# Two-layer transformer trunk with attention mixers and gated feed-forward blocks

A Trainium2 kernel in raw Bass, and a series of changes to it. Each change is traced through the code, then its result is given.

The kernel runs 1024 tokens of width 1024 through two layers, each a norm, a value/query/key projection, attention over four units, an output projection, and a SiLU-gated feed-forward block. The operands of the projections and of the feed-forward block are split into a high and a low float32r part: ACT copies the high part, DVE subtracts to get the low part, and PE forms three matmuls per product in PSUM. SP issues most of the loads into SBUF regions that several names share, such as `RG`, `RVB` and `QST`. Pool computes the inverse square roots of the norms and most of the low parts of the stacked queries and keys. The five engines run their own instruction streams, and only counting semaphores such as `wv_lo`, `ht_done` and `stack_lo` order them.

## The inputs

The reference program's inputs, by name, type and shape:

~~~text
x: float32 [1, 1024, 1024]
norm_mix: float32 [2, 1024]
norm_ffn: float32 [2, 1024]
ev_w_in: float32 [1, 1024, 2048]
ev_w_out: float32 [1, 1024, 1024]
ev_q_gain: float32 [1, 64]
ev_k_gain: float32 [1, 64]
ev_lambda_q1: float32 [1, 64]
ev_lambda_k1: float32 [1, 64]
ev_lambda_q2: float32 [1, 64]
ev_lambda_k2: float32 [1, 64]
ev_subln_gain: float32 [1, 128]
ev_pool_w: float32 [1, 4, 128, 128]
ev_pool_scale: float32 [1, 512]
od_w_in: float32 [1, 1024, 3072]
od_w_out: float32 [1, 1024, 1024]
od_conv_w: float32 [1, 3, 512]
od_q_gain: float32 [1, 64]
od_k_gain: float32 [1, 64]
ffn_w_gate: float32 [2, 1024, 2816]
ffn_w_up: float32 [2, 1024, 2816]
ffn_w_down: float32 [2, 2816, 1024]
~~~

## The kernel

This version passes the check below. Parts that the changes do not touch are left out, as marked.

~~~python
from contextlib import ExitStack
import numpy as np
import concourse.bass as bass
from concourse import mybir
F32 = mybir.dt.float32
F32R = mybir.dt.float32r
BF16 = mybir.dt.bfloat16
ALU = mybir.AluOpType
ACT = mybir.ActivationFunctionType
AX_X = mybir.AxisListType.X
P = 128
TOK = 1024
D = 1024
NT = TOK // P
KC = D // P
HALF = 512
FF = 2816
FC = FF // P
FG = FC // 2
EPS = 1e-6
MASKED = -1.0e30
HD = 64
UNITS = 4
POOL_W = (2, 4, 8, 16)
BRANCHES = ((128, 1), (512, 4), (2048, 16))
LAMBDA_INIT = 0.2
# ... lines 27 to 43 left out
    def __init__(self, eng, sem):
        self.eng, self.sem, self.n, self.reg = eng, sem, 0, 0
    def did(self, ins):
        ins.then_inc(self.sem, 1)
        self.n += 1
    def wait(self):
        self.eng.wait_ge(self.sem, self.reg + self.n if not isinstance(self.reg, int) else self.n)
    def link(self, ins):
        self.did(ins)
        self.wait()
def trunk(nc, a, out):
    ctx = ExitStack()
    with ctx:
        base = (nc.sbuf_base + 31) // 32 * 32
        names = {}
        def at(name, shape, dt, offset):
            size = int(np.prod(shape[1:])) * (2 if dt == BF16 else 4)
            names[name] = (offset, size)
            return nc.alloc_sbuf_tensor_at(name, shape, dt, offset=base + offset)
        KB = 1024
# ... lines 64 to 67 left out
        X = at("X", [P, NT, D], F32, oX)
        HH = at("HH", [P, KC, TOK], F32R, oHH)
        HL = at("HL", [P, KC, TOK], F32R, oHL)
# ... lines 71 to 74 left out
        Y = at("Y", [P, NT, HALF], F32, oA)
# ... lines 76 to 79 left out
        OUT_W = ((WOh, WOl), (WDh, WDl))
        U = at("U", [P, 4, TOK], F32, oB)
# ... lines 82 to 85 left out
        QK = at("QK", [P, 2 * UNITS, TOK], F32, oC)
        V = at("V", [P, NT, HALF], F32, oV)
        RG = at("RG", [P, 2, KC, P], F32, oRG)
        SQ = [at(f"SQ{b}", [P, HALF], F32, oRG + 2 * KB * b) for b in range(2)]
        QN = [at(f"QN{b}", [P, HALF], F32, oRG + 4 * KB + 2 * KB * b) for b in range(2)]
        QST = [at(f"QST{m}", [P, TOK], F32R, oRG + 4 * KB * m) for m in range(2)]
        RD = at("RD", [P, 2, D], F32, oRD)
        RV = at("RV", [P, 4, HALF], F32, oRD)
        RVB = at("RVB", [P, 4, HALF], F32, oRG)
        RVS = (RV, RVB)
        RQ = [at(f"RQ{b}", [P, 2, HALF], F32, oRD + 4 * KB * b) for b in range(2)]
        T0 = at("T0", [P, TOK], F32, oT)
        T1 = at("T1", [P, TOK], F32, oT + 4 * KB)
        DIST = at("DIST", [P, TOK], F32, oT)
        MASK = at("MASK", [P, TOK], F32, oT + 4 * KB)
        GB = at("GB", [P, D], F32, oK)
        JUNK = at("JUNK", [P, D], BF16, oK + 4 * KB)
        PW = at("PW", [P, 4, P], F32, oK + 4 * KB)
        IDN = at("IDN", [P, P], F32, oK + 6 * KB)
        so = [oK + 6 * KB + 512]
        def small(name, n):
            t = at(name, [P, n], F32, so[0])
            so[0] += (4 * n + 31) // 32 * 32
            return t
        K1 = [[at(f"K1{b}{m}", [P, TOK], F32R, oHH + 16 * KB * b + 4 * KB * m) for m in range(2)] for b in range(2)]
        K2 = [[at(f"K2{b}{m}", [P, TOK], F32R, oHH + 16 * KB * b + 8 * KB + 4 * KB * m) for m in range(2)] for b in range(2)]
        BIAS = [at(f"BIAS{m}", [P, TOK], F32, oHL + 4 * KB * m) for m in range(2)]
        PT = [at(f"PT{m}", [P, TOK], F32, oHL + 8 * KB + 4 * KB * m) for m in range(2)]
        PR = [[at(f"PR{m}{b}", [P, TOK], F32, oHL + 16 * KB + 8 * KB * m + 4 * KB * b) for b in range(2)] for m in range(2)]
        YJ = at("YJ", [P, P], F32, oHL + 12 * KB)
        SM = small("SM", 16 + 64)
        SSQ = small("SSQ", NT)
        MSQ = small("MSQ", NT)
        RST = small("RST", NT)
        QSS = small("QSS", 2 * 8)
        QMS = small("QMS", 2 * 8)
        QRS = small("QRS", 2 * 8)
        COLS = small("COLS", 21)
        GQ, CW, PSC, SUBG = COLS[:, 0:4], COLS[:, 4:16], COLS[:, 16:20], COLS[:, 20:21]
        EXPO = small("EXPO", 8)
        EPSP = small("EPSP", 8)
        NMX = small("NMX", 4)
        DEN = small("DEN", 4)
        RDN = small("RDN", 4)
        SCB = small("SCB", 2)
        YSS = small("YSS", 32)
        YRS = small("YRS", 32)
        LM = small("LM", 6)
        LV = at("LV", [P, 4, HD], F32, oV)
        LJ = at("LJ", [P, HD], F32, oV + 2 * KB)
        assert base + so[0] <= nc.sbuf_top, (base + so[0], nc.sbuf_top)
        PS = ctx.enter_context(nc.psum_tensor("PS", [P, 8 * HALF], F32))
        def bank(b, n=1):
            return PS[:, b * HALF:(b + n) * HALF]
        def sem(name):
            return ctx.enter_context(nc.semaphore(name))
        def sems(name, n=2):
            return [sem(f"{name}{i}") for i in range(n)]
        X_PARTS = ((0, 1), (1, 2), (2, 4), (4, 8))
        X_PART = [q for q, (t0, t1) in enumerate(X_PARTS) for _t in range(t0, t1)]
# ... lines 146 to 199 left out
        V_COL = (1024, 2560)
        QK_COL = (0, 1536)
        JOBS = ([1536 + P * j for j in range(4)],
                [o + P * j for j in range(4) for o in (512, 1024, 0)])
        OUT_ORDER = ((2, 3, 0, 1), (0, 1, 2, 3))
        OUT_BANKS = 2 * NT
        STACK = [(K1, 0, 0, TOK), (K1, 1, 0, TOK)] + [(QST, m, c0, c1) for c0, c1 in ((0, 256), (256, TOK)) for m in range(2)]
        STACK0 = [(into, m, c0, c1) for into, c0, c1 in ((K1, 0, HALF), (QST, 0, HALF), (K1, HALF, TOK), (QST, HALF, TOK))
                  for m in range(2)]
        STACKS = len(STACK)
        LAYER_STACKS = len(STACK0) + UNITS * STACKS
        def stacks_before(L, u):
            return LAYER_STACKS * L + len(STACK0) - STACKS + STACKS * u
        def halves(m):
            rows = (slice(0, HD), slice(HD, P))
            return rows[m], rows[1 - m]
        def stack(step, b, u):
            into, m, c0, c1 = step
            own, other = halves(m)
            dst = into[b][m] if into is K1 else into[m]
            row = UNITS + u if into is K1 else u
            return QK[own, row, c0:c1], dst[own, c0:c1], dst[other, c0:c1]
        TURNS = [(m, i, c) for i in range(NT) for m in range(2) for c in range(i // 4 + 1)]
        def turn_bank(L, m, i, c):
            return bank(4 + c) if L == 0 else bank(4 + TURNS.index((m, i, c)) % 3)
        def weighed(L, m, i):
            return bank(6 + i % 2)[:, 0:P] if L == 0 else bank(7)[:, 0:HD]
        def norm_banks(n, t):
            b = 2 * (t % 2) + (4 if n % 2 == 1 and t >= NT - 2 else 0)
            return bank(b, 2)
# ... lines 230 to 238 left out
        def _(sp):
            def gain(n):
                sp.dma_start(GB[:], gains[n].broadcast_to([P, D])).then_inc(gain_in[n], 16)
            xv = a["x"][0].rearrange("(t p) d -> p t d", p=P)
            def load_x(q):
                t0, t1 = X_PARTS[q]
                sp.dma_start(X[:, t0:t1, :], xv[:, t0:t1, :]).then_inc(x_in[q], 16)
# ... lines 246 to 248 left out
            for L in range(2):
                wi = w_in[L][0].rearrange("(k p) n -> p k n", p=P)
                for h in range(2):
                    if L == 1:
                        if h == 0:
                            sp.wait_ge(wd_lo[0], FG)
                        else:
                            sp.wait_ge(w_lo[0], FC)
                    sp.dma_start(RVS[h][:], wi[:, 4 * h:4 * h + 4, V_COL[L]:V_COL[L] + HALF]).then_inc(wv_raw[h], 16)
                    if L == 0 and h == 0:
                        load_x(2)
                if L == 0:
                    load_x(3)
                    for j, nm in enumerate(("ev_lambda_q1", "ev_lambda_k1", "ev_lambda_q2", "ev_lambda_k2")):
                        sp.dma_start(LV[:, j, :], a[nm].broadcast_to([P, HD])).then_inc(lam_in, 16)
                sp.wait_ge(wv_lo, 2 * L + 2)
                for j, col in enumerate(JOBS[L]):
                    if j >= 2:
                        sp.wait_ge(ja_lo[L], j - 1)
                    elif L == 1:
                        sp.wait_ge(w_lo[0], FC)
                    sp.dma_start(RG[:, j % 2], wi[:, :, col:col + P]).then_inc(ja_raw[L][j % 2], 16)
                sp.wait_ge(wv_lo, 2 * L + 2)
                for s in range(2):
                    for q in range(4):
# ... lines 274 to 278 left out
                sp.wait_ge(uc_done, 4) if L == 0 else sp.wait_ge(ja_free[1][2], 1 + 4)
                sp.dma_start(DIST[:], a["tables"][0]).then_inc(tab_in, 16)
                sp.dma_start(MASK[:], a["tables"][1 + L]).then_inc(tab_in, 16)
                if L == 0:
                    sp.wait_ge(sq_done, NT)
# ... lines 284 to 304 left out
                def load_gu(c):
                    sp.dma_start(RG[:, 0], wgv[:, :, bass.ds(c * P, P)]).then_inc(gu_raw[L], 16)
                    sp.dma_start(RG[:, 1], wuv[:, :, bass.ds(c * P, P)]).then_inc(gu_raw[L], 16)
                def load_gu_next(c):
                    sp.wait_ge(w_lo[L], c)
                    load_gu(c)
                def load_wd(g):
                    sp.wait_ge(wd_lo[L], g)
                    sp.dma_start(RD[:], wdv[bass.ds(g, 1)].rearrange("o p r n -> p (o r) n")).then_inc(wd_raw[L], 16)
# ... lines 314 to 342 left out
        def _(pool):
            nc.gpsimd.memset(IDN[:], 0.0).then_inc(idn_ok, 1)
            nc.gpsimd.memset(EXPO[:], -0.5).then_inc(idn_ok, 1)
            nc.gpsimd.memset(EPSP[:], P * EPS).then_inc(idn_ok, 1)
            pool.wait_ge(idn_ok, 3)
            nc.gpsimd.affine_select(out=IDN[:], in_=IDN[:], compare_op=ALU.not_equal, fill=1.0, base=0,
                                    pattern=[[-1, P]], channel_multiplier=1).then_inc(idn_ok, 1)
            def norm_power(n):
                for t in range(NT):
                    pool.wait_ge(ms_done, NT * n + t + 1)
                    nc.gpsimd.tensor_tensor(RST[:, t:t + 1], MSQ[:, t:t + 1], EXPO[:, 0:1], ALU.pow).then_inc(rs_done, 1)
            for L in range(2):
                norm_power(2 * L)
                with pool.Fori(0, NT) as i:
                    for b in range(2):
                        pool.wait_ge(qk_ms, 2 * NT * L + 2 * i + b + 1)
                        nc.gpsimd.tensor_tensor(QRS[:, 8 * b:8 * b + 8], QMS[:, 8 * b:8 * b + 8], EXPO[:, 0:8],
                                                ALU.pow).then_inc(qk_rs, 1)
                with pool.Fori(0, 2) as it:
                    for b in range(2):
                        for k in range(STACKS):
                            n = stacks_before(L, 2 * it + b + 1) + k
                            src, hi, lo = stack(STACK[k], 1 - b, 2 if b else 2 * it + 1)
                            pool.wait_ge(stack_hi, n + 1)
                            pool.wait_ge(stack_lo, n)
                            nc.gpsimd.tensor_tensor(lo, src, hi.bitcast(F32), ALU.subtract).then_inc(stack_lo, 1)
                        if L == 0:
                            g = 16 * it + 8 * b
                            sums = YSS[:, bass.ds(g, NT)]
                            pool.wait_ge(y_sq, g + NT)
                            pool.wait_ge(stack_lo, n + 1)
                            nc.gpsimd.tensor_tensor(sums, sums, EPSP[:], ALU.add).then_inc(y_ms, 1)
                            pool.wait_ge(y_ms, 2 * it + b + 1)
                            nc.gpsimd.tensor_tensor(YRS[:, bass.ds(g, NT)], sums, EXPO[:, 0:NT], ALU.pow).then_inc(y_rs, 1)
                            pool.wait_ge(y_rs, 2 * it + b + 1)
                norm_power(2 * L + 1)
        @block.tensor
        def _(pe):
            def mm3(dst, lh, ll, rh, rl, first, last):
                pe.matmul(dst, lh, rh, start=first, stop=False)
                pe.matmul(dst, lh, rl, start=False, stop=False)
                return pe.matmul(dst, ll, rh, start=False, stop=last)
            def columns(wh, wl, b0, halves=(0, 1), ks=range(KC)):
                for n in halves:
                    for k in ks:
                        ts = slice(HALF * n, HALF * n + HALF)
                        last = mm3(bank(b0 + n), wh[:, k, :], wl[:, k, :], HH[:, k, ts], HL[:, k, ts], k == 0, k == KC - 1)
                return last
            def norm_transpose(n, t):
                pe.wait_ge(hn_done, NT * n + t + 1)
                if n % 2 == 1 and t >= NT - 2:
                    pe.wait_ge(od_add[n // 2], 4 + 4 * OUT_BANKS)
                elif t >= 2:
                    pe.wait_ge(ht_done, NT * n + t - 1)
                src = (T0, T1)[t % 2]
                for k in range(KC):
                    last = pe.transpose(norm_banks(n, t)[:, P * k:P * k + P], src[:, P * k:P * k + P], IDN[:])
                last.then_inc(tp_done, 1)
            def value_tile(L, t):
                pe.wait_ge(ht_done, NT * (2 * L) + t + 1)
                if t >= 4:
                    pe.wait_ge(v_out, NT * L + t - 3)
                for k in range(KC):
                    if t == 0 and k % 4 == 0:
                        pe.wait_ge(wv_lo, 2 * L + k // 4 + 1)
                    wh, wl = WVh[k // 4][:, k % 4, :], WVl[k // 4][:, k % 4, :]
                    ts = slice(P * t, P * t + P)
                    last = mm3(bank(4 + t % 4), HH[:, k, ts], HL[:, k, ts], wh, wl, k == 0, k == KC - 1)
                last.then_inc(v_pe, 1)
            def down_tile(lh, ll, ck, wh, wl, t, n0, done, added):
                ts = slice(P * t, P * t + P)
# ... lines 414 to 420 left out
            def score(L, m, b, g, i):
                pe.wait_ge(s_mx[m][L], g + i + 1)
                keys = P * (i + 1)
                for c0 in range(0, keys, HALF):
                    c1 = min(keys, c0 + HALF)
                    q, dst = QST[m][:, P * i:P * i + P], PS[:, 1024 * m + c0:1024 * m + c1]
                    pe.matmul(dst, q, K1[b][m][:, c0:c1], start=True, stop=False)
                    last = pe.matmul(dst, q, K2[b][m][:, c0:c1], start=False, stop=True)
                last.then_inc(s_pe[m][L], 1)
# ... lines 430 to 464 left out
                    pe.sem_inc(f, 4)
                pe.sem_inc(bank_free[L], NT)
            pe.wait_ge(idn_ok, 4)
            for L in range(2):
                if L == 0:
                    for t in range(NT + 2):
                        if t < NT:
                            norm_transpose(0, t)
                        if t >= 2:
                            value_tile(0, t - 2)
                else:
                    pe.wait_ge(hid_lo[0], FC)
                    pe.wait_ge(wd_lo[0], FG)
                    pe.wait_ge(mul_ok[0], FC)
                    for t in range(NT + 2):
                        if t < NT:
# ... lines 481 to 487 left out
                    for t in range(2, NT):
                        value_tile(1, t)
                pe.wait_ge(ht_done, NT * (2 * L) + NT)
                pe.wait_ge(v_out, NT * L + NT)
                per, pairs = (2, 2) if L == 0 else (6, 3)
# ... lines 493 to 499 left out
                    def qk_turn(t):
                        pe.wait_ge(qk_n, 2 * NT * L + NT * s + t + 1)
                        for j in range(4):
                            last = pe.transpose(bank(t)[:, P * j:P * j + P], QN[t % 2][:, P * j:P * j + P], IDN[:])
                        last.then_inc(qk_tp, 1)
# ... lines 505 to 533 left out
                with pe.Fori(0, 2) as it:
                    for b in range(2):
# ... lines 536 to 538 left out
                        pe.wait_ge(staged[b], 64 * (2 * L + it) + 64)
                        pe.wait_ge(stack_lo, stacks + 4 if b else LAYER_STACKS * L + 4 + (LAYER_STACKS // 2 - 2) * it)
                        score(L, 0, b, g, 0)
                        score(L, 1, b, g, 0)
                        if L == 0:
                            score(0, 0, b, g, 1)
                        for i in range(NT):
                            if i == L:
                                pe.wait_ge(stack_lo, stacks + STACKS)
                            if i == 2 + L and b == 0:
                                pe.wait_ge(staged_rest, 64 * L + 64)
                            if L == 0:
                                if i < NT - 1:
                                    score(L, 1, b, g, i + 1)
                                if i > 0:
                                    weigh(L, 0, u, g, h, i - 1)
                                if i < NT - 2:
# ... lines 556 to 585 left out
                for m in range(L + 1):
                    pe.wait_ge(o_ok[m][L], 2 + 8 * UNITS)
                for g in range(4):
                    pair = OUT_ORDER[L][g]
# ... lines 590 to 598 left out
                        down_tile(HH, HL, 2 * pair, *OUT_W[g % 2], t, g * OUT_BANKS, od_pe[L], od_add[L])
                        if g == 0 and t in ((1, 3, 5, 7), (3, 7))[L]:
                            turn_y(t // 2 if L == 0 else 2 + t // 4)
                        if g == 3 and t >= 2:
                            norm_transpose(n, t - 2)
                n = 2 * L + 1
                def gate_up(c, p):
                    pe.wait_ge(w_lo[L], c + 1)
                    columns(WGh[p][:, 0], WGl[p][:, 0], 0)
                    columns(WGh[p][:, 1], WGl[p][:, 1], 2).then_inc(gu_pe[L], 1)
                def down_half(grp, s, s_mod):
                    if s_mod % 2 == 0:
                        pe.wait_ge(hid_lo[L], 2 * grp + 2)
                        pe.wait_ge(wd_lo[L], grp + 1)
                    wh, wl = (WOh, WOl) if isinstance(grp, int) and grp == FG - 1 else (WDh, WDl)
                    for t in range(4 * (s_mod % 2), 4 * (s_mod % 2) + 4):
                        down_tile(HIDh, HIDl, 2 * (s_mod // 2 % 2), wh, wl, t, grp * OUT_BANKS, fd_pe[L], fd_add[L])
                pe.wait_ge(w_lo[L], 1)
                pe.wait_ge(ht_done, NT * n + NT - 3)
                columns(WGh[0][:, 0], WGl[0][:, 0], 0, (0,))
                pe.wait_ge(ht_done, NT * n + NT - 2)
                columns(WGh[0][:, 1], WGl[0][:, 1], 2, (0,), range(KC // 2))
                norm_transpose(n, NT - 2)
                columns(WGh[0][:, 1], WGl[0][:, 1], 2, (0,), range(KC // 2, KC))
                norm_transpose(n, NT - 1)
                pe.wait_ge(w_lo[L], 2)
                pe.wait_ge(ht_done, NT * n + NT - 1)
                columns(WGh[1][:, 0], WGl[1][:, 0], 4, (0,))
                pe.wait_ge(ht_done, NT * n + NT)
                columns(WGh[0][:, 0], WGl[0][:, 0], 0, (1,))
                columns(WGh[0][:, 1], WGl[0][:, 1], 2, (1,)).then_inc(gu_pe[L], 1)
                columns(WGh[1][:, 0], WGl[1][:, 0], 4, (1,))
                columns(WGh[1][:, 1], WGl[1][:, 1], 6).then_inc(gu_pe[L], 1)
                with pe.Fori(0, 4) as i:
                    for s in range(4):
# ... lines 634 to 646 left out
        def _(act):
            act.dma_start(SM[:], a["small"]).then_inc(const_in, 16)
            act.dma_start(COLS[:], a["columns"]).then_inc(const_in, 16)
            def copy(dst, src, **kw):
                return nc.scalar.activation(dst, src, ACT.Copy, **kw)
            def norm_square(n, t):
                last_ready(act, n, t)
                if NT * n + t > 0:
                    act.wait_ge(sq_done, NT * n + t)
                nc.scalar.activation(JUNK[:], X[:, t, :], ACT.Square, accum_out=SSQ[:, t:t + 1]).then_inc(sq_done, 1)
            def norm_hi(n, t):
                act.wait_ge(tp_done, NT * n + t + 1)
                src = norm_banks(n, t).rearrange("p (k c) -> p k c", c=P)
                copy(HH[:, :, P * t:P * t + P], src).then_inc(hh_done, 1)
            def value_out(L, t):
                act.wait_ge(v_pe, NT * L + t + 1)
                copy(V[:, t, :], bank(4 + t % 4)).then_inc(v_out, 1)
            def split_v(L, h):
                act.wait_ge(wv_raw[h], 16 * (L + 1))
                if L == 1:
                    act.wait_ge(fd_pe[0], (FG - 1) * OUT_BANKS)
                copy(WVh[h][:], RVS[h][:]).then_inc(wv_hi, 1)
            def split_job(L, j):
                act.wait_ge(ja_raw[L][j % 2], 16 * (j // 2 + 1))
                if j >= 2:
                    act.wait_ge(ja_pe[L], j - 1)
                elif L == 1:
                    act.wait_ge(gu_pe[0], FC)
                copy(WGh[0][:, j % 2], RG[:, j % 2]).then_inc(ja_hi[L], 1)
            def split_qk(L, r):
                act.wait_ge(wq_raw[L][r % 2], 16 * (r // 2 + 1))
# ... lines 678 to 680 left out
                    act.wait_ge(qk_pe, 2 * NT * L + NT * ((r - 2) // 4 + 1))
                else:
                    act.wait_ge(wq_pe[L], 3 * ((r - 2) // 4) + (r - 2) % 4 + 1)
                copy(WQh[r % 2][:], RQ[r % 2][:]).then_inc(wq_hi, 1)
            for L in range(2):
                n = 2 * L
                for t in range(NT + 3):
                    if t >= 3:
                        norm_hi(n, t - 3)
                    if t < NT:
                        norm_square(n, t)
                    if t in ((0, 1), (3, NT))[L]:
                        split_v(L, t // NT if L else t)
                    if L == 0 and t == 6:
                        act.wait_ge(lam_sum, 2)
                        nc.scalar.activation(LM[:, 2:4], LM[:, 0:2], ACT.Exp).then_inc(lam_exp, 1)
                    if t in ((4, 6), (NT + 1, NT + 2))[L]:
                        split_job(L, (t - 4) // 2 if L == 0 else t - NT - 1)
                    if L == 0 and t >= 6:
                        value_out(0, t - 6)
                for t in range(NT - 3 if L == 0 else 0, NT):
                    value_out(L, t)
                jobs = len(JOBS[L])
                for j in range(jobs):
                    if j == jobs - 1:
                        split_qk(L, 0)
                    act.wait_ge(ja_pe[L], j + 1)
# ... lines 708 to 718 left out
                def qk_out(s, t):
                    act.wait_ge(qk_tp, 2 * NT * L + NT * s + t + 1)
                    dst = QK[:, 4 * s:4 * s + 4, P * t:P * t + P]
                    c = 2 * L + s
                    copy(dst, bank(t).rearrange("p (j c) -> p j c", c=P), scale=GQ[:, c:c + 1]).then_inc(bank_free[L], 1)
                def stack_high(step, b, u):
                    src, hi, _lo = stack(step, b, u)
                    copy(hi, src).then_inc(stack_hi, 1)
# ... lines 727 to 755 left out
                        def expo(m, i):
                            act.wait_ge(s_mx[m][L], g + i + 2)
                            c = m + 2 * (i % 2)
                            pr = PR[m][i % 2][:, 0:P * (i + 1)]
                            nc.scalar.activation(pr, pr, ACT.Exp, bias=NMX[:, c:c + 1], scale=-1.0,
                                                 accum_out=DEN[:, c:c + 1]).then_inc(s_ex[m][L], 1)
                        def turned(m, i):
                            act.wait_ge(t_pe[m][L], g + i + 3)
                            w = P * (i + 1) if L == 0 else min(HALF, P * (i + 1))
                            src = PS[:, 4 * HALF:4 * HALF + w] if L == 0 else turn_bank(1, m, i, 0)[:, 0:w]
                            copy(PT[m][:, 0:w], src).then_inc(t_ea[m][L], 1)
                        def scaled(i):
                            act.wait_ge(o_pe[0][0], g + i + 1)
                            c = 2 * (i % 2)
                            act.wait_ge(o_ok[0][0], g + i + 2)
                            nc.scalar.activation(YJ[:], weighed(0, 0, i), ACT.Square, scale=RDN[:, c:c + 1],
                                                 accum_out=YSS[:, bass.ds(g + i, 1)]).then_inc(y_sq, 1)
                            copy(Y[:, i, bass.ds((2 * it + b) * P, P)], weighed(0, 0, i), scale=RDN[:, c:c + 1]).then_inc(o_ok[0][0], 1)
# ... lines 774 to 799 left out
                        if L == 0:
                            turned(0, NT - 1)
                        for k in (4, 5):
                            stack_high(STACK[k], *following)
                        if L == 0:
                            scaled(NT - 1)
                def y_hi(j):
                    act.wait_ge(yt_pe, 4 * L + j + 1)
                    kw = dict(scale=SUBG[:, 0:1]) if L == 0 else {}
                    copy(HH[:, (0, 4)[L] + j, :], PS[:, 1024 * (j % 2):1024 * (j % 2) + 1024], **kw).then_inc(yt_hi, 1)
                def split_o(g):
                    act.wait_ge(wo_raw[L], 16 * (g + 1))
                    if g == 0:
                        for m in range(L + 1):
                            act.wait_ge(o_pe[m][L], 8 * UNITS)
                    elif g == 1:
                        act.wait_ge(uh_lo[L], 4)
                    else:
                        act.wait_ge(od_pe[L], (g - 1) * OUT_BANKS)
                    copy(OUT_W[g % 2][0][:], RD[:]).then_inc(wo_hi, 1)
                def u_hi(c):
                    copy(HH[:, (4, 0)[L] + c, :], U[:, c, :]).then_inc(uh_hi[L], 1)
                if L == 0:
                    act.wait_ge(mix_ok, 4)
                act.wait_ge(stack_hi, LAYER_STACKS * (L + 1) - 4)
                act.wait_ge(stack_lo, LAYER_STACKS * (L + 1) - 4)
                u_hi(0)
                u_hi(1)
                split_o(0)
                if L == 0:
                    u_hi(2)
                    u_hi(3)
                y_hi(0)
                y_hi(1)
                if L == 1:
# ... lines 835 to 842 left out
                def split_gu(c, p):
                    act.wait_ge(gu_raw[L], 32 * c + 32)
                    if isinstance(c, int) and c == 0:
                        act.wait_ge(yt_pe, 4 * L + 4)
                    elif isinstance(c, int) and c == 1:
                        act.wait_ge(od_pe[L], 3 * OUT_BANKS)
                    else:
                        act.wait_ge(gu_pe[L], c - 1)
                    copy(WGh[p][:], RG[:]).then_inc(w_hi[L], 1)
                def split_d(g):
                    act.wait_ge(wd_raw[L], 16 * g + 16)
                    last = isinstance(g, int) and g == FG - 1
                    if last:
                        act.wait_ge(gu_pe[L], FC)
                    elif isinstance(g, int) and g == 0:
                        act.wait_ge(od_pe[L], 4 * OUT_BANKS)
                    else:
                        act.wait_ge(fd_pe[L], g * OUT_BANKS)
                    copy((WOh if last else WDh)[:], RD[:]).then_inc(wd_hi[L], 1)
                def silu(c):
                    act.wait_ge(gu_pe[L], c + 1)
                    b = 4 if isinstance(c, int) and c == 1 else 0
                    if b:
                        act.wait_ge(mul_ok[L], 1)
                    nc.scalar.activation(T0[:], bank(b, 2), ACT.Silu).then_inc(silu_ok[L], 1)
                def hidden_hi(c, slot):
                    act.wait_ge(mul_ok[L], c + 1)
                    copy(HIDh[:, slot, :], T1[:]).then_inc(hid_hi[L], 1)
                split_gu(0, 0)
                for t in range(NT + 3):
                    if t >= 3:
                        norm_hi(n, t - 3)
                    if t < NT:
                        norm_square(n, t)
                    if t == NT:
                        split_gu(1, 1)
                split_d(0)
                for c in range(2):
                    silu(c)
                    hidden_hi(c, c)
                    split_gu(c + 2, c)
# ... lines 884 to 896 left out
        def _(dve):
            seq = Tally(dve, dve_seq)
            v = nc.vector
            def low(dst, src, hi):
                return v.tensor_tensor(dst, src, hi.bitcast(F32), ALU.subtract)
# ... lines 902 to 905 left out
            def lambda_sums():
                dve.wait_ge(lam_in, 64)
                for j in range(2):
                    v.tensor_tensor_reduce(out=LJ[:], in0=LV[:, 2 * j, :], in1=LV[:, 2 * j + 1, :], scale=1.0, scalar=0.0,
                                           op0=ALU.mult, op1=ALU.add, accum_out=LM[:, j:j + 1]).then_inc(lam_sum, 1)
                    dve.wait_ge(lam_sum, j + 1)
            def norm_mean(n, t):
                dve.wait_ge(sq_done, NT * n + t + 1)
                v.tensor_scalar(MSQ[:, t:t + 1], SSQ[:, t:t + 1], 1.0 / D, EPS, ALU.mult, ALU.add).then_inc(ms_done, 1)
            def norm_apply(n, t):
                dve.wait_ge(rs_done, NT * n + t + 1)
                if t == 0:
                    dve.wait_ge(gain_in[n], 16)
                if t >= 2:
                    dve.wait_ge(tp_done, NT * n + t - 1)
                last_ready(dve, n, t)
                v.scalar_tensor_tensor(out=(T0, T1)[t % 2][:], in0=X[:, t, :], scalar=RST[:, t:t + 1], in1=GB[:],
                                       op0=ALU.mult, op1=ALU.mult).then_inc(hn_done, 1)
            def norm_lo(n, t):
                dve.wait_ge(hh_done, NT * n + t + 1)
                cols = slice(P * t, P * t + P)
                src = norm_banks(n, t).rearrange("p (k c) -> p k c", c=P)
                low(HL[:, :, cols], src, HH[:, :, cols]).then_inc(ht_done, 1)
            def split_v(L, h):
                dve.wait_ge(wv_hi, 2 * L + h + 1)
                low(WVl[h][:], RVS[h][:], WVh[h][:]).then_inc(wv_lo, 1)
            def split_job(L, j):
                dve.wait_ge(ja_hi[L], j + 1)
                low(WGl[0][:, j % 2], RG[:, j % 2], WGh[0][:, j % 2]).then_inc(ja_lo[L], 1)
            def split_qk(L, r):
                dve.wait_ge(wq_hi, 8 * L + r + 1)
                low(WQl[r % 2][:], RQ[r % 2][:], WQh[r % 2][:]).then_inc(wq_lo, 1)
            def add(done, added, n, t, h):
                dve.wait_ge(done, n + 1)
                xs = X[:, t, HALF * h:HALF * h + HALF]
                v.tensor_tensor(xs, bank(4 + h + 2 * (t % 2)), xs, ALU.add).then_inc(added, 1)
            for L in range(2):
                n = 2 * L
                for t in range(NT + 3):
                    if t >= 3:
                        norm_lo(n, t - 3)
                    if L == 1 and t < NT:
                        if t == 0:
                            dve.wait_ge(fd_add[0], 4 + (FG - 1) * OUT_BANKS)
                        for h in range(2):
                            add(fd_pe[0], fd_add[0], (FG - 1) * OUT_BANKS + 2 * t + h, t, h)
                    if 1 <= t <= NT:
                        norm_apply(n, t - 1)
                    if t < NT:
                        norm_mean(n, t)
                    if t in ((1, 2), (3, NT))[L]:
                        split_v(L, t // NT if L else t - 1)
                    if t == 5 and L == 0:
                        lambda_sums()
                    if t in ((4, 6), (NT + 1, NT + 2))[L]:
                        split_job(L, (t - 4) // 2 if L == 0 else t - NT - 1)
                if L == 0:
                    dve.wait_ge(lam_exp, 1)
# ... lines 964 to 1003 left out
                def qk_stats(s, t):
                    b = t % 2
                    dve.wait_ge(qk_sq, 2 * NT * L + NT * s + t + 1)
                    seq.link(v.tensor_reduce(QSS[:, 8 * b:8 * b + 8], SQ[b][:].rearrange("p (g d) -> p g d", d=HD), AX_X, ALU.add))
                    v.tensor_scalar(QMS[:, 8 * b:8 * b + 8], QSS[:, 8 * b:8 * b + 8], 1.0 / HD, EPS, ALU.mult,
                                    ALU.add).then_inc(qk_ms, 1)
# ... lines 1010 to 1033 left out
                att = Tally(dve, att_seq[L])
                def bias(m, b, hd):
                    att.did(v.scalar_tensor_tensor(out=BIAS[m if L else b][:], in0=DIST[:], scalar=SM[:, bass.ds(hd + 8 * L, 1)],
                                                   in1=MASK[:], op0=ALU.mult, op1=ALU.add))
                dve.wait_ge(tab_in, 32 * L + 32)
                bias(0, 0, 0)
                qk_apply(1, NT - 1)
                for k, step in enumerate(STACK0):
                    src, hi, lo = stack(step, 0, 0)
                    if k == 4 and L == 1:
                        bias(1, 0, 1)
                    dve.wait_ge(stack_hi, LAYER_STACKS * L + k + 1)
                    if k > 0:
                        dve.wait_ge(stack_lo, LAYER_STACKS * L + k)
                    v.tensor_tensor(lo, src, hi.bitcast(F32), ALU.subtract).then_inc(stack_lo, 1)
                if L == 0:
                    for c in (1, 3):
                        dve.wait_ge(mx_pe, c + 1)
                        v.tensor_scalar(U[:, c, :], bank(2 * c, 2), PSC[:, c:c + 1], None, ALU.mult).then_inc(mix_ok, 1)
                per_iter = 2 * (1 + 8 * 2) if L == 0 else 2 * (2 + 16)
                before = att.n
                with dve.Fori(0, 2) as it:
                    att.reg = per_iter * it
                    for b in range(2):
                        u = 2 * it + b
                        g, h4 = 16 * it + 8 * b, 8 * it + 4 * b
                        def biased(m, i):
                            dve.wait_ge(s_pe[m][L], g + i + 1)
                            dve.wait_ge(t_pe[m][L], g + i + 1) if m <= L else None
                            dve.sem_inc(waited, 1)
                            keys, c = P * (i + 1), m + 2 * (i % 2)
# ... lines 1065 to 1068 left out
                        def turned(m, i):
                            if i >= 4:
                                dve.wait_ge(t_pe[m][L], g + i + 3)
                                w = P * (i + 1)
                                v.tensor_copy(PT[m][:, HALF:w], turn_bank(1, m, i, 1)[:, 0:w - HALF]).then_inc(t_ed[m][1], 1)
# ... lines 1074 to 1084 left out
                        def scaled(m, i):
                            c = m + 2 * (i % 2)
                            dve.wait_ge(s_ex[m][1], g + i + 1)
                            att.link(v.reciprocal(RDN[:, c:c + 1], DEN[:, c:c + 1]))
                            dve.wait_ge(o_pe[m][1], g + i + 1)
                            v.tensor_scalar(Y[:, i, bass.ds(u * P + HD * m, HD)], weighed(1, m, i), RDN[:, c:c + 1], None,
                                            ALU.mult).then_inc(o_ok[m][1], 1)
# ... lines 1092 to 1125 left out
                def y_lo(j):
                    dve.wait_ge(yt_hi, 4 * L + j + 1)
                    src, c = PS[:, 1024 * (j % 2):1024 * (j % 2) + 1024], (0, 4)[L] + j
                    if L == 0:
                        v.scalar_tensor_tensor(out=HL[:, c, :], in0=src, scalar=SUBG[:, 0:1], in1=HH[:, c, :].bitcast(F32),
                                               op0=ALU.mult, op1=ALU.subtract).then_inc(yt_lo, 1)
                    else:
                        low(HL[:, c, :], src, HH[:, c, :]).then_inc(yt_lo, 1)
                def split_o(g):
                    dve.wait_ge(wo_hi, 4 * L + g + 1)
                    low(OUT_W[g % 2][1][:], RD[:], OUT_W[g % 2][0][:]).then_inc(wo_lo, 1)
                n = 2 * L + 1
                def u_lo(c):
                    at_c = (4, 0)[L] + c
                    dve.wait_ge(uh_hi[L], c + 1)
                    low(HL[:, at_c, :], U[:, c, :], HH[:, at_c, :]).then_inc(uh_lo[L], 1)
                def add_tiles(t0, t1):
                    for t in range(t0, t1):
                        for h in range(2):
                            add(od_pe[L], od_add[L], 2 * t + h, t, h)
                if L == 0:
                    dve.wait_ge(mix_ok, 4)
                    dve.wait_ge(t_pe[0][0], 2 + 8 * UNITS)
                att.wait()
                u_lo(0)
                u_lo(1)
                split_o(0)
                if L == 0:
                    dve.wait_ge(y_rs, UNITS)
                    dve.wait_ge(o_ok[0][0], 2 + 8 * UNITS)
                    for t in range(NT):
                        ys = Y[:, t, :].rearrange("p (h d) -> p h d", d=P)
                        by = YRS[:].rearrange("p (h t) -> p h t", t=NT)[:, :, t:t + 1].broadcast_to([P, 4, P])
                        v.tensor_tensor(ys, ys, by, ALU.mult).then_inc(y_ok, 1)
                    u_lo(2)
                    add_tiles(0, 2)
# ... lines 1162 to 1189 left out
                def split_gu(c, p):
                    dve.wait_ge(w_hi[L], c + 1)
                    low(WGl[p][:], RG[:], WGh[p][:]).then_inc(w_lo[L], 1)
                def split_d(g):
                    dve.wait_ge(wd_hi[L], g + 1)
                    wh, wl = (WOh, WOl) if isinstance(g, int) and g == FG - 1 else (WDh, WDl)
                    low(wl[:], RD[:], wh[:]).then_inc(wd_lo[L], 1)
                def product(c):
                    dve.wait_ge(silu_ok[L], c + 1)
                    if not isinstance(c, int) or c > 0:
                        dve.wait_ge(hid_lo[L], c)
                    b = 6 if isinstance(c, int) and c == 1 else 2
                    v.tensor_tensor(T1[:], bank(b, 2), T0[:], ALU.mult).then_inc(mul_ok[L], 1)
                def hidden_lo(c, slot):
                    dve.wait_ge(hid_hi[L], c + 1)
                    low(HIDl[:, slot, :], T1[:], HIDh[:, slot, :]).then_inc(hid_lo[L], 1)
                split_gu(0, 0)
                for t in range(NT + 3):
                    if t >= 3:
                        norm_lo(n, t - 3)
                    if t < NT:
                        if t == 0:
                            dve.wait_ge(od_add[L], 4 + 3 * OUT_BANKS)
                        for h in range(2):
                            add(od_pe[L], od_add[L], 3 * OUT_BANKS + 2 * t + h, t, h)
                    if 1 <= t <= NT:
                        norm_apply(n, t - 1)
                    if t < NT:
                        norm_mean(n, t)
                    if t == NT:
                        split_gu(1, 1)
                split_d(0)
                for c in range(2):
                    product(c)
                    hidden_lo(c, c)
                    split_gu(c + 2, c)
# ... lines 1226 to 1248 left out
_INS = ["x", "norm_mix", "norm_ffn", "ev_w_in", "ev_w_out", "ev_lambda_q1", "ev_lambda_k1",
        "ev_lambda_q2", "ev_lambda_k2", "ev_pool_w", "od_w_in", "od_w_out",
        "ffn_w_gate", "ffn_w_up", "ffn_w_down"]
def columns_of(inputs):
    gains = [np.tile(np.asarray(inputs[n])[0], 2)[:, None] for n in ("ev_q_gain", "ev_k_gain", "od_q_gain", "od_k_gain")]
    taps = np.asarray(inputs["od_conv_w"])[0].reshape(12, P).T
    scale = np.asarray(inputs["ev_pool_scale"])[0].reshape(4, P).T
    return np.ascontiguousarray(np.concatenate(gains + [taps, scale, np.asarray(inputs["ev_subln_gain"]).T], axis=1))
def kernel(**inputs):
# ... lines 1258 to 1264 left out
    aps = {n[3:]: nc.dram_tensor(n, x.shape, mybir.dt.from_np(x.dtype), kind="ExternalInput").ap() for n, x in arrays.items()}
    out = nc.dram_tensor("out_x", (1, TOK, D), F32, kind="ExternalOutput").ap()
# ... lines 1267 to 1270 left out
~~~

## The check

Each version is built for the chip and then run in the instruction-level simulator with its race detector on. The run must end, and the outputs must be finite and agree with the reference within bounds. A version can fail by a data race (a PSUM bank conflict among them), a semaphore race, a deadlock, NaN or inf, wrong values, a read of memory that it has not written, or a refusal by the build. The simulator fills memory that was never written with NaN and refuses most reads of bytes that still belong to an earlier tile.

## Change 1, to the kernel above

~~~diff
--- before.py
+++ after.py
@@ -219,6 +219,7 @@
             dst = into[b][m] if into is K1 else into[m]
             row = UNITS + u if into is K1 else u
             return QK[own, row, c0:c1], dst[own, c0:c1], dst[other, c0:c1]
+        WV_LO = ((1, 2), (4, 6))
         TURNS = [(m, i, c) for i in range(NT) for m in range(2) for c in range(i // 4 + 1)]
         def turn_bank(L, m, i, c):
             return bank(4 + c) if L == 0 else bank(4 + TURNS.index((m, i, c)) % 3)
@@ -255,13 +256,12 @@
                         else:
                             sp.wait_ge(w_lo[0], FC)
                     sp.dma_start(RVS[h][:], wi[:, 4 * h:4 * h + 4, V_COL[L]:V_COL[L] + HALF]).then_inc(wv_raw[h], 16)
-                    if L == 0 and h == 0:
-                        load_x(2)
-                if L == 0:
+                if L == 0:
+                    load_x(2)
                     load_x(3)
                     for j, nm in enumerate(("ev_lambda_q1", "ev_lambda_k1", "ev_lambda_q2", "ev_lambda_k2")):
                         sp.dma_start(LV[:, j, :], a[nm].broadcast_to([P, HD])).then_inc(lam_in, 16)
-                sp.wait_ge(wv_lo, 2 * L + 2)
+                sp.wait_ge(wv_lo, WV_LO[L][1])
                 for j, col in enumerate(JOBS[L]):
                     if j >= 2:
                         sp.wait_ge(ja_lo[L], j - 1)
@@ -351,6 +351,12 @@
                 for t in range(NT):
                     pool.wait_ge(ms_done, NT * n + t + 1)
                     nc.gpsimd.tensor_tensor(RST[:, t:t + 1], MSQ[:, t:t + 1], EXPO[:, 0:1], ALU.pow).then_inc(rs_done, 1)
+                    if n == 2 and t in (1, 2, 4, 5):
+                        q = (1, 2, 4, 5).index(t)
+                        h, ks = q // 2, slice(2 * (q % 2), 2 * (q % 2) + 2)
+                        pool.wait_ge(wv_hi, 2 + h + 1)
+                        nc.gpsimd.tensor_tensor(WVl[h][:, ks, :], RVS[h][:, ks, :], WVh[h][:, ks, :].bitcast(F32),
+                                                ALU.subtract).then_inc(wv_lo, 1)
             for L in range(2):
                 norm_power(2 * L)
                 with pool.Fori(0, NT) as i:
@@ -404,7 +410,7 @@
                     pe.wait_ge(v_out, NT * L + t - 3)
                 for k in range(KC):
                     if t == 0 and k % 4 == 0:
-                        pe.wait_ge(wv_lo, 2 * L + k // 4 + 1)
+                        pe.wait_ge(wv_lo, WV_LO[L][k // 4])
                     wh, wl = WVh[k // 4][:, k % 4, :], WVl[k // 4][:, k % 4, :]
                     ts = slice(P * t, P * t + P)
                     last = mm3(bank(4 + t % 4), HH[:, k, ts], HL[:, k, ts], wh, wl, k == 0, k == KC - 1)
@@ -468,10 +474,10 @@
             for L in range(2):
                 if L == 0:
                     for t in range(NT + 2):
+                        if t >= 2:
+                            value_tile(0, t - 2)
                         if t < NT:
                             norm_transpose(0, t)
-                        if t >= 2:
-                            value_tile(0, t - 2)
                 else:
                     pe.wait_ge(hid_lo[0], FC)
                     pe.wait_ge(wd_lo[0], FG)
@@ -684,13 +690,17 @@
                 copy(WQh[r % 2][:], RQ[r % 2][:]).then_inc(wq_hi, 1)
             for L in range(2):
                 n = 2 * L
-                for t in range(NT + 3):
-                    if t >= 3:
-                        norm_hi(n, t - 3)
+                lag = 2 + L
+                for t in range(NT + lag):
+                    if t >= lag:
+                        norm_hi(n, t - lag)
+                    if L == 0 and t == 2:
+                        split_v(0, 0)
+                        split_v(0, 1)
                     if t < NT:
                         norm_square(n, t)
-                    if t in ((0, 1), (3, NT))[L]:
-                        split_v(L, t // NT if L else t)
+                    if L == 1 and t in (1, 4):
+                        split_v(1, t // 4)
                     if L == 0 and t == 6:
                         act.wait_ge(lam_sum, 2)
                         nc.scalar.activation(LM[:, 2:4], LM[:, 0:2], ACT.Exp).then_inc(lam_exp, 1)
@@ -698,7 +708,7 @@
                         split_job(L, (t - 4) // 2 if L == 0 else t - NT - 1)
                     if L == 0 and t >= 6:
                         value_out(0, t - 6)
-                for t in range(NT - 3 if L == 0 else 0, NT):
+                for t in range(NT - 4 if L == 0 else 0, NT):
                     value_out(L, t)
                 jobs = len(JOBS[L])
                 for j in range(jobs):
@@ -926,8 +936,8 @@
                 cols = slice(P * t, P * t + P)
                 src = norm_banks(n, t).rearrange("p (k c) -> p k c", c=P)
                 low(HL[:, :, cols], src, HH[:, :, cols]).then_inc(ht_done, 1)
-            def split_v(L, h):
-                dve.wait_ge(wv_hi, 2 * L + h + 1)
+            def split_v(h):
+                dve.wait_ge(wv_hi, h + 1)
                 low(WVl[h][:], RVS[h][:], WVh[h][:]).then_inc(wv_lo, 1)
             def split_job(L, j):
                 dve.wait_ge(ja_hi[L], j + 1)
@@ -942,7 +952,7 @@
             for L in range(2):
                 n = 2 * L
                 for t in range(NT + 3):
-                    if t >= 3:
+                    if L == 1 and t >= 3:
                         norm_lo(n, t - 3)
                     if L == 1 and t < NT:
                         if t == 0:
@@ -951,10 +961,13 @@
                             add(fd_pe[0], fd_add[0], (FG - 1) * OUT_BANKS + 2 * t + h, t, h)
                     if 1 <= t <= NT:
                         norm_apply(n, t - 1)
+                    if L == 0 and 2 <= t < NT + 2:
+                        norm_lo(0, t - 2)
+                    if L == 0 and t == 2:
+                        split_v(0)
+                        split_v(1)
                     if t < NT:
                         norm_mean(n, t)
-                    if t in ((1, 2), (3, NT))[L]:
-                        split_v(L, t // NT if L else t - 1)
                     if t == 5 and L == 0:
                         lambda_sums()
                     if t in ((4, 6), (NT + 1, NT + 2))[L]:
~~~

The change moves layer 1's `WVl` subtraction to Pool as four half-pieces counted through `WV_LO`, and reorders the norm, `split_v`, `value_tile` and X-load steps around it. Two things are to be checked: whether every `wv_lo` threshold matches the increments DVE and Pool make before `WVl` is read or `RG` refilled, and whether the reordered waits on PE, ACT, DVE and Pool can all be met.

In layer 0 DVE's `split_v(0)` and `split_v(1)` raise `wv_lo` to 1 and 2, the two thresholds of `WV_LO[0]`. In layer 1 Pool adds four: two halves of `WVl[0]` after tiles 1 and 2 (counts 3, 4), two of `WVl[1]` after tiles 4 and 5 (5, 6). Each Pool core works its queue in order, so 4 and 6 mean whole tensors. SP waits for 6 before loading `RG`, and pieces 5 and 6 stand behind `wv_hi` 4, so ACT and Pool have both read `RVS[1]`.

In layer 0, PE's `value_tile(0, t - 2)` needs `ht_done` t - 1. DVE gives it in its step t, after `norm_apply(0, t - 1)`, which asks PE only for transpose t - 3; ACT's `norm_hi(0, t - 2)` asks for transpose t - 2, an earlier PE step. `v_out` t - 5 follows the product of PE step t - 4. ACT's splits at t == 2 wait only on SP's loads, and DVE's only on ACT's `wv_hi`.

In layer 1 Pool waits for `wv_hi` 3 and 4 after raising `rs_done` for tiles 1 and 4. ACT's step 4 needs transposes of tiles 0 and 1, and count 6 needs none past tile 2. In the kernel above `wv_lo` 4 came from DVE's step NT, after `norm_lo(n, 5)`, so PE's layer 1 product already stood behind transpose 5, and no circle closes.

Verdict: it passes the check.

Result: the version passed the check.

## Change 2, to the kernel above

~~~diff
--- before.py
+++ after.py
@@ -255,9 +255,8 @@
                         else:
                             sp.wait_ge(w_lo[0], FC)
                     sp.dma_start(RVS[h][:], wi[:, 4 * h:4 * h + 4, V_COL[L]:V_COL[L] + HALF]).then_inc(wv_raw[h], 16)
-                    if L == 0 and h == 0:
-                        load_x(2)
-                if L == 0:
+                if L == 0:
+                    load_x(2)
                     load_x(3)
                     for j, nm in enumerate(("ev_lambda_q1", "ev_lambda_k1", "ev_lambda_q2", "ev_lambda_k2")):
                         sp.dma_start(LV[:, j, :], a[nm].broadcast_to([P, HD])).then_inc(lam_in, 16)
~~~

The change issues `load_x(2)` after both layer 0 `RVS` loads instead of between them. Two things are to be checked: whether every reader of `X[:, 2:4, :]` waits on `x_in[2]` rather than on the order of the DMAs, and whether SP reaches `load_x(2)` in layer 0 without a wait that itself depends on those tiles.

`X_PARTS` cuts the tokens into four parts, and `load_x(q)` raises `x_in[q]`, one semaphore per part; tiles 2 and 3 belong to part 2. The first readers, ACT's `norm_square` and DVE's `norm_apply`, both call `last_ready`, whose body is left out, ahead of their read of `X[:, t, :]`, and those calls are untouched. The skill page on DMA states that two transfers on one queue are not ordered by issue and that only the full completion count shows that data has landed. A count of 16 on `x_in[2]` therefore means the same wherever the load is issued.

In layer 0 the loop over `h` reaches no wait, since both `sp.wait_ge` lines stand under `if L == 1`. SP queues the two `RVS` loads, then `load_x(2)`, `load_x(3)` and the lambda loads. Its next wait is `wv_lo` 2, which DVE raises in step 2 after `norm_mean(0, 2)`, and that needs tile 2. The load is already queued by then, so the wait is met. `X`, `RV` and `RVB` have their own places, so the loads do not overwrite each other.

Verdict: it passes the check.

Result: the version passed the check.

## Change 3, on top of change 1

~~~diff
--- before.py
+++ after.py
@@ -256,12 +256,13 @@
                         else:
                             sp.wait_ge(w_lo[0], FC)
                     sp.dma_start(RVS[h][:], wi[:, 4 * h:4 * h + 4, V_COL[L]:V_COL[L] + HALF]).then_inc(wv_raw[h], 16)
-                if L == 0:
-                    load_x(2)
+                    if L == 0 and h == 0:
+                        load_x(2)
+                if L == 0:
                     load_x(3)
                     for j, nm in enumerate(("ev_lambda_q1", "ev_lambda_k1", "ev_lambda_q2", "ev_lambda_k2")):
                         sp.dma_start(LV[:, j, :], a[nm].broadcast_to([P, HD])).then_inc(lam_in, 16)
-                sp.wait_ge(wv_lo, WV_LO[L][1])
+                sp.wait_ge(wv_lo, 2 * L + 2)
                 for j, col in enumerate(JOBS[L]):
                     if j >= 2:
                         sp.wait_ge(ja_lo[L], j - 1)
~~~

The change puts `load_x(2)` back between the layer 0 `RVS` loads and sets SP's `wv_lo` wait before the `JOBS` loads to `2 * L + 2`. Two things are to be checked: whether that count, in layer 1, implies that ACT and Pool have finished reading `RVS[1]` before `RG` is overwritten, and whether `x_in[2]` still gates every read of `X[:, 2:4, :]`.

In layer 1 `2 * L + 2` is 4. Pool raises `wv_lo` to 3 and 4 with the two halves of `WVl[0]`, after waiting for `wv_hi` 3, which ACT gives in `split_v(1, 0)` on `wv_raw[0]` 32. `wv_raw[1]` 32 is asked for only in `split_v(1, 1)`, ACT's step 4; its `wv_hi` 4 gates counts 5 and 6.

`RVS[1]` is `RVB`, 4 * 512 floats at `oRG`, the same 8 KB as `RG`. SP queues the `RVB` load, passes `wv_lo` 4 on `RVS[0]` alone, finds `w_lo[0]` already at `FC`, and queues the first `JOBS` load into `RG[:, 0]`. Nothing has told SP that the `RVB` load has landed, and the shared queue does not order the two writes. The second load can land among or under the first. Past that, ACT's copy and Pool's last two pieces could also read job columns as value weights; the two writes conflict before those reads.

`load_x(2)` still raises `x_in[2]`, and SP meets no wait before it in layer 0, so the second place holds.

Verdict: it fails with a data race.

Result: the version failed with a data race.

~~~text
RaceCondition: Single-core race (core 0)
WRITE(RG_74) without proper synchronization with prior op WRITE(RVB_83) that updates wv_raw1 to 32, but this WRITE only waited on wv_raw1 >= 16. Both are SDMA packets (numbered per (queue, engine) ring, over the whole run, in the order their producers registered them): prior is packets on HWDGE queue of SP (qSPDynamicHW) engines 0,1,2,3,4,5,6,7,8,9,10,11,12,13,14,15 (#108 on engine 0); current is packets on HWDGE queue of SP (qSPDynamicHW) engines 0,1,2,3,4,5,6,7,8,9,10,11,12,13,14,15 (#109 on engine 0): same ring (engine 0), but no packet from #108 up to (not including) #109 carries DMB or WB [cut]
[cut]
~~~

## Change 4, on top of change 1

~~~diff
--- before.py
+++ after.py
@@ -1063,6 +1063,13 @@
                     for c in (1, 3):
                         dve.wait_ge(mx_pe, c + 1)
                         v.tensor_scalar(U[:, c, :], bank(2 * c, 2), PSC[:, c:c + 1], None, ALU.mult).then_inc(mix_ok, 1)
+                att = Tally(dve, att_seq[L])
+                def bias(m, b, hd):
+                    att.did(v.scalar_tensor_tensor(out=BIAS[m if L else b][:], in0=DIST[:], scalar=SM[:, bass.ds(hd + 8 * L, 1)],
+                                                   in1=MASK[:], op0=ALU.mult, op1=ALU.add))
+                dve.wait_ge(tab_in, 32 * L + 32)
+                for m in range(L + 1):
+                    bias(m, 0, m)
                 per_iter = 2 * (1 + 8 * 2) if L == 0 else 2 * (2 + 16)
                 before = att.n
                 with dve.Fori(0, 2) as it:
@@ -1158,11 +1165,9 @@
                             add(od_pe[L], od_add[L], 2 * t + h, t, h)
                 if L == 0:
                     dve.wait_ge(mix_ok, 4)
-                    dve.wait_ge(t_pe[0][0], 2 + 8 * UNITS)
-                att.wait()
+                split_o(0)
                 u_lo(0)
                 u_lo(1)
-                split_o(0)
                 if L == 0:
                     dve.wait_ge(y_rs, UNITS)
                     dve.wait_ge(o_ok[0][0], 2 + 8 * UNITS)
@@ -1218,8 +1223,6 @@
                     low(HIDl[:, slot, :], T1[:], HIDh[:, slot, :]).then_inc(hid_lo[L], 1)
                 split_gu(0, 0)
                 for t in range(NT + 3):
-                    if t >= 3:
-                        norm_lo(n, t - 3)
                     if t < NT:
                         if t == 0:
                             dve.wait_ge(od_add[L], 4 + 3 * OUT_BANKS)
@@ -1227,9 +1230,11 @@
                             add(od_pe[L], od_add[L], 3 * OUT_BANKS + 2 * t + h, t, h)
                     if 1 <= t <= NT:
                         norm_apply(n, t - 1)
+                    if t >= 3:
+                        norm_lo(n, t - 3)
                     if t < NT:
                         norm_mean(n, t)
-                    if t == NT:
+                    if t == 4:
                         split_gu(1, 1)
                 split_d(0)
                 for c in range(2):
~~~

The change adds a second `att` Tally and bias pass, puts DVE's `split_o(0)` first in place of two waits, moves `norm_lo` after `norm_apply`, and runs DVE's `split_gu(1, 1)` at `t == 4`. Two things are to be checked: whether `att`'s count equals the value of `att_seq[L]` at every wait, and whether ACT can raise `w_hi[L]` to 2 while DVE waits at `t == 4`.

In layer 0 the first `bias(0, 0, 0)` raises `att_seq[0]` to 1. The added lines build a new `Tally` on that semaphore with `self.n` at 0 and run the bias again, so the semaphore goes to 2 while `att.n` is 1. In trip 0 `att.reg` is 34 * 0, and a wait asks for 1, which the first pass already gave.

The second pass may still be writing `BIAS[0]` when `biased` reads it on the same engine. Its printed waits, `s_pe` and `t_pe`, come from PE, and the skill page on VectorE states that the drain does not make a same-engine read after write safe. Both passes write the same product, so this one read would not harm a chip. The lag stays, though: in layer 1 it is 2, and `att.link(v.reciprocal(...))` no longer waits for its own `RDN`.

The second place also fails. ACT splits `WGh[1]` at `t == NT`; its step 7 opens with `norm_hi(n, 4)`, which needs `norm_apply(n, 4)` from DVE's step 5, while DVE stands at step 4. That circle lies behind attention, so the bias race is met first.

Verdict: it fails with a data race.

Result: the version failed with a data race.

~~~text
RaceCondition: Single-core race (core 0)
READ(BIAS0_102) without proper synchronization with prior op WRITE(BIAS0_102) which is DVE instruction #135, but this READ is only synchronized with DVE instructions through #134.
Prior Instruction I-10106 : DVE TensorScalarPtr wait:S[tab_in]>=32 out=[dt.float32@BIAS0_102_set:[[1024, 128], [1, 1024]]] in=[dt.float32@DIST_88_set:[[1024, 128], [1, 1024]], dt.float32@SM_111_set:[[80, 128], [1, 1]], dt.float32@MASK_89_set:[[1024, 128], [1, 1024]]] op0=AluOpType.mult reverse0=False op1=AluOpType.add reverse1=False apply_transpose=False is_tensor_scalar_addr=False is_scalar_tensor_tensor=True is_tensor_tensor_scan=False negate_second_output=False  update:S[att_seq0]++1
[cut]
~~~

## Change 5, on top of change 1

~~~diff
--- before.py
+++ after.py
@@ -549,10 +549,10 @@
                         if L == 0:
                             score(0, 0, b, g, 1)
                         for i in range(NT):
-                            if i == L:
+                            if i == 0:
                                 pe.wait_ge(stack_lo, stacks + STACKS)
-                            if i == 2 + L and b == 0:
-                                pe.wait_ge(staged_rest, 64 * L + 64)
+                                if b == 0:
+                                    pe.wait_ge(staged_rest, 64 * L + 64)
                             if L == 0:
                                 if i < NT - 1:
                                     score(L, 1, b, g, i + 1)
@@ -608,10 +608,10 @@
                         if g == 3 and t >= 2:
                             norm_transpose(n, t - 2)
                 n = 2 * L + 1
-                def gate_up(c, p):
+                def gate_up(c, p, b=0):
                     pe.wait_ge(w_lo[L], c + 1)
-                    columns(WGh[p][:, 0], WGl[p][:, 0], 0)
-                    columns(WGh[p][:, 1], WGl[p][:, 1], 2).then_inc(gu_pe[L], 1)
+                    columns(WGh[p][:, 0], WGl[p][:, 0], b)
+                    columns(WGh[p][:, 1], WGl[p][:, 1], b + 2).then_inc(gu_pe[L], 1)
                 def down_half(grp, s, s_mod):
                     if s_mod % 2 == 0:
                         pe.wait_ge(hid_lo[L], 2 * grp + 2)
@@ -622,14 +622,11 @@
                 pe.wait_ge(w_lo[L], 1)
                 pe.wait_ge(ht_done, NT * n + NT - 3)
                 columns(WGh[0][:, 0], WGl[0][:, 0], 0, (0,))
+                norm_transpose(n, NT - 2)
                 pe.wait_ge(ht_done, NT * n + NT - 2)
                 columns(WGh[0][:, 1], WGl[0][:, 1], 2, (0,), range(KC // 2))
-                norm_transpose(n, NT - 2)
+                norm_transpose(n, NT - 1)
                 columns(WGh[0][:, 1], WGl[0][:, 1], 2, (0,), range(KC // 2, KC))
-                norm_transpose(n, NT - 1)
-                pe.wait_ge(w_lo[L], 2)
-                pe.wait_ge(ht_done, NT * n + NT - 1)
-                columns(WGh[1][:, 0], WGl[1][:, 0], 4, (0,))
                 pe.wait_ge(ht_done, NT * n + NT)
                 columns(WGh[0][:, 0], WGl[0][:, 0], 0, (1,))
                 columns(WGh[0][:, 1], WGl[0][:, 1], 2, (1,)).then_inc(gu_pe[L], 1)
~~~

The change moves PE's `stack_lo` and `staged_rest` waits to `i == 0`, gives `gate_up` a bank argument, and rearranges the first FFN columns around the last two transposes. Two things are to be checked: whether both token halves of each `WGh[1]` product reach their banks, after `w_lo[L]` reaches 2, before `silu(1)` and `product(1)` read, and whether the waits at `i == 0` can be met there.

After the first `then_inc(gu_pe[L], 1)` PE runs `columns(WGh[1][:, 0], WGl[1][:, 0], 4, (1,))`, which fills bank 4 + 1 = 5, and then the up columns into banks 6 and 7, raising `gu_pe[L]` to 2. The deleted line with `(0,)` was the one that filled bank 4. On count 2 `silu(1)` takes b = 4 and reads `bank(4, 2)`, banks 4 and 5.

Bank 4 was last written by `norm_transpose(n, NT - 2)`: for odd n and t = 6 `norm_banks` gives 0 + 4, and its chunks 0 to 3 lie in bank 4. So SiLU takes transposed activations as the gate for tokens 0 to 511 of hidden chunk 1, and `product(1)` carries them into the down projection of both layers. The dropped `w_lo[L]` wait does no harm: DVE splits `WGl[1]` at `t == NT`, ahead of the `norm_lo(n, 7)` that raises `ht_done` to the count PE awaits.

At `i == 0` both thresholds keep their numbers; `stack_lo` stood there already in layer 0. These waits set when PE goes on, not what it writes. The missing half gives finite, wrong outputs.

Verdict: it gives wrong values.

Result: the version gave wrong values.

~~~text
output 0 (1, 1024, 1024): relative error 2.355e-01 (under 2e-2 is asked for); farthest at (0, 377, 738): -3.5730371475219727 for 0.22093236446380615
~~~
